# A change to a kernel

A Trainium2 kernel in raw Bass. Each change is traced through the code before it is run; then its result is given, and at the end why.

## The inputs

From the reference program:

~~~python
D_MODEL = 1024
BATCH = 1
SEQ = 2048
DEPTH = 2
DEC_BATCH = 8
DEC_SEQ = 1
PAST_LEN = 2048
PAGE_SIZE = 128
D_MIX = D_MODEL
A_HEADS = 8
A_KV_HEADS = 2
A_HEAD_DIM = 64
A_GROUP = A_HEADS // A_KV_HEADS
A_WIDTH = A_HEADS * A_HEAD_DIM
KV_WIDTH = A_KV_HEADS * A_HEAD_DIM
WINDOW = 128
BLOCK = 128
ROPE_THETA = 10000.0
B_WIDTH = D_MIX // 4
B_HEAD_DIM = 64
B_HEADS = B_WIDTH // B_HEAD_DIM
DECAY_LORA = 32
AAA_LORA = 32
B_SHIFT = 3 * B_WIDTH + DECAY_LORA + AAA_LORA
LNX_EPS = 1e-5 * 8 ** 2
C_WIDTH = D_MIX - A_WIDTH - B_WIDTH
C_BLOCKS = 4
C_BLOCK_DIM = C_WIDTH // C_BLOCKS
CONV_W = 4
LRU_C = 8.0
EPS = 1e-6
IN_SIZES = (A_WIDTH, KV_WIDTH, KV_WIDTH, A_WIDTH, B_SHIFT, B_WIDTH, C_WIDTH, C_WIDTH)
P_IN = sum(IN_SIZES)
IN_OFFSETS = tuple(int(o) for o in np.cumsum(IN_SIZES)[:-1])
B_OFFSETS = (B_WIDTH, 2 * B_WIDTH, 3 * B_WIDTH, 3 * B_WIDTH + DECAY_LORA)
kernel_name = "hymba_swa_rwkv7_rglru_step"
~~~

The reference program's inputs, by name, type and shape:

~~~text
x_prompt: float32 [1, 2048, 1024]
x_sample: float32 [8, 1, 1024]
c_prompt: float32 [1, 1024]
c_sample: float32 [8, 1024]
cache_swa_k: float32 [2, 8, 128, 2, 64]
cache_swa_v: float32 [2, 8, 128, 2, 64]
state_rwkv_shift: float32 [2, 8, 832]
state_rwkv_wkv: float32 [2, 8, 4, 64, 64]
state_lru_conv: float32 [2, 8, 3, 256]
state_lru_h: float32 [2, 8, 256]
norm_pre: float32 [2, 1024]
norm_post: float32 [2, 1024]
w_mod: float32 [2, 1024, 3072]
b_mod: float32 [2, 3072]
w_in: float32 [2, 1024, 2880]
w_out: float32 [2, 1024, 1024]
attn_sinks: float32 [2, 8]
rwkv_mu: float32 [2, 832]
rwkv_w0: float32 [2, 256]
rwkv_w_up: float32 [2, 32, 256]
rwkv_a0: float32 [2, 256]
rwkv_a_up: float32 [2, 32, 256]
rwkv_k_k: float32 [2, 256]
rwkv_k_a: float32 [2, 256]
rwkv_r_k: float32 [2, 4, 64]
rwkv_lnx_w: float32 [2, 256]
rwkv_lnx_b: float32 [2, 256]
lru_conv_w: float32 [2, 4, 256]
lru_conv_b: float32 [2, 256]
lru_gate_a_w: float32 [2, 4, 64, 64]
lru_gate_a_b: float32 [2, 256]
lru_gate_x_w: float32 [2, 4, 64, 64]
lru_gate_x_b: float32 [2, 256]
lru_lambda: float32 [2, 256]
~~~

## The kernel

This version passes the check below. Parts that the changes do not touch are left out, as marked.

~~~python
from contextlib import ExitStack
import numpy as np
import concourse.bass as bass
from concourse import mybir
ALU = mybir.AluOpType
ACT = mybir.ActivationFunctionType
F32 = mybir.dt.float32
BF16 = mybir.dt.bfloat16
AX_X = mybir.AxisListType.X
P = 128
D = 1024
KC = D // P
SEQ = 2048
NT = SEQ // P
DEPTH = 2
B = 8
# ... lines 17 to 20 left out
CH = 64
NCH = P // CH
PAIRS = 2
U = PAIRS * NCH
# ... lines 25 to 28 left out
EPS = 1e-6
# ... lines 30 to 34 left out
PIN = 2880
C_R, C_K, C_V, C_WA, C_KA, C_VA, C_XC, C_Q, C_GB, C_GC, C_GA = (
    0, 256, 512, 768, 832, 960, 1088, 1344, 1856, 2112, 2368)
COLUMNS_IN = {C_VA: 1728, C_XC: 1472, C_Q: 960}
PRM = {}
# ... lines 40 to 53 left out
def DONE(n):
    return n + 2
# ... lines 56 to 98 left out
def AT(step, l):
    steps = next(x for x in (PE_STEPS, ACT_STEPS, DVE_STEPS) if step in x)
    return l * len(steps) + steps.index(step) + 1
DCHUNKS = [(128 * j, 128) for j in range(6)] + [(C_WA, 64), (C_KA, 128)] + [(C_Q + 128 * j, 128) for j in range(4)] + \
    [(C_XC, 128), (C_XC + 128, 128), (C_VA, 128), (C_GB, 128), (C_GB + 128, 128), (C_GC, 128), (C_GC + 128, 128)] + \
    [(C_GA + 128 * j, 128) for j in range(4)]
DGROUPS = ((C_R, 512, (0, 1, 2, 3)), (C_V, 448, (4, 5, 6, 7)), (C_Q, 512, (8, 9, 10, 11)), (C_VA, 384, (14, 12, 13)),
           (C_GB, 512, (15, 16, 17, 18)), (C_GA, 512, (19, 20, 21, 22)))
MODG = 3 * D // 512
MROW, MFOLD = (1, 2, 4, 6, 8, 10), (3, 5, 7, 9, 11, 12)
CG = 32
# ... lines 110 to 112 left out
HEADG = 2 * D // 512
ROWS = HEADG + len(DGROUPS) + 2
# ... lines 115 to 118 left out
def program(nc, d):
    with ExitStack() as ctx:
# ... lines 121 to 124 left out
        Win = sb("w_in", [P, KC, PIN])
# ... lines 126 to 142 left out
        hT = sb("hT", [P, KC, 2, P])
        stA = sb("stA", [P, 512])
        stBC = sb("stBC", [P, 2, 4, P])
        qk = sb("qk", [P, 640])
        rope = sb("rope", [P, 64])
        pB = sb("pB", [P, 7, P + 1])
        xs = sb("xs", [P, 7, P])
        yT = sb("yT", [P, KC, P])
# ... lines 151 to 153 left out
        RB = sb("RB", [P, 1024])
        small = sb("small", [P, 64])
# ... lines 156 to 163 left out
        Q = sb("Q", [P, U, CH])
        RH = sb("RH", [P, PAIRS, HD])
        Ub = sb("Ub", [P, PAIRS, HD])
        S = sb("S", [P, 2, PAIRS, HD])
# ... lines 168 to 175 left out
        xsT = sb("xsT", [P, KC, B])
# ... lines 177 to 186 left out
        stB = stBC[:, 0].rearrange("p c t -> p (c t)")
# ... lines 188 to 198 left out
        smp = {k: sem("d_" + k) for k in SAMPLE_SEMS}
        L = {k: sem("l_" + k) for k in (
            "const", "prm", "win", "win_rk", "win_wka", "win_v", "win_gb", "wout", "wmod0", "wmod1", "wmod2", "wmod3", "wmod4", "wmod5", "mod_mm", "modT_mm", "row_mm", "row_out", "act_head", "mod_act", "x2_in", "mod_out", "gpc", "gp_mm", "g0_mm", "g0_out",
            "gp_out", "sp1", "sp2", "sp3", "settled", "padded", "state", "x_in", "rope_in", "xr_in", "y_out",
            "dve_t", "c_in", "dve_x", "pool_t", "pool_x", "pool_w", "act_t", "dve_l", "zeros", "layer_end", "dve_d")}
# ... lines 204 to 218 left out
        pj = view(23 * B, 23, B)
        dx = view(7 * B, 7, B)
        du, dv1, dkr, dkm, da, dw, dgr, dgi, dth, daa = (view(2 * B, 2, B) for _ in range(10))
        dq1, dq2, dkk, dyv, dbv = (view(2 * B) for _ in range(5))
        Vc = RB[:, :].rearrange("p (b c) -> p b c", b=B)
# ... lines 224 to 236 stand in the diff
        ysp = yT[:, 4:6, :].rearrange("p a t -> p (a t)").rearrange("p (k b) -> p k b", b=CG)
        ys = ysp[:, :, 0:B]
        PTd = yT[:, 1, 0:64]
        Pnd = yT[:, 2, 0:64]
        Vnd = yT[:, 3, :]
# ... lines 242 to 253 left out
        junk2 = stBC[:, :, :, :].rearrange("p a c t -> p (a c) t")
# ... lines 255 to 259 left out
        def con(name):
            o, n = CST[name]
            return cst[:, o:o + n]
# ... lines 263 to 275 stand in the diff
        def _(sp):
            sp.sem_inc(L["y_out"], 16)
# ... lines 278 to 283 left out
            def load_late(first, end):
                for i in range(first, end):
                    b = LATE[i % 6]
                    sp.wait_ge(L["mod_mm"], 4 * HEADG + max(i - 5, 0))
                    if b == 3:
                        sp.wait_ge(L["modT_mm"], 1)
                    sp.dma_start(wlate[b], d["w_mod"][0, 4 * HEADG + i]).then_inc(wmod_in[b], 16)
            def load_w_in(l):
                for name, col, width in WIN_PIECES:
                    c = COLUMNS_IN[col] if col in COLUMNS_IN else col
                    sp.dma_start(Win[:, :, col:col + width], d["w_in"][l][:, :, c:c + width]).then_inc(L[name], 16)
# ... lines 295 to 301 left out
            sp.dma_start(qk[:, 0:384], d["masks"]).then_inc(L["const"], 16)
            for l in range(DEPTH):
# ... lines 304 to 323 left out
                mixed = l < DEPTH - 1
                if l == 0:
# ... lines 326 to 329 left out
                    sp.dma_start(xsT[:, :, :], d["x_s"]).then_inc(smp["x_s"], 16)
# ... lines 331 to 383 left out
                sp.dma_start(d["vo_s"][l], pj[:, 14, :]).then_inc(smp["stored"], 16)
                sp.dma_start(d["shifto_s"][l], pj[:, 0:7, :]).then_inc(smp["stored"], 16)
# ... lines 386 to 394 left out
            sp.dma_start(d["y_s"], xsT[:, :, :]).then_inc(smp["x_s"], 16)
# ... lines 396 to 400 left out
        def _(pe):
# ... lines 402 to 414 left out
            def column_groups(out, lhs, rhs):
                for k in range(KC):
                    c = CG * (k % 4)
                    last = mm(out[c:c + CG, :], lhs[:, k, :], rhs(k), start=k < 4, stop=k >= 4)
                return last
            for l in range(DEPTH):
                def to_channels(buf, row, out, rows, chunks):
                    pe.wait_ge(L["row_out"], row + 1)
                    for start, width, column in chunks:
                        last = mm(out[0:width, column:column + rows], buf[:, start:start + width],
                                  fold[:, 0:rows], start=True, stop=True)
                    return last
                def mod_channels(g):
                    return to_channels(rowbuf[g % 2], g, M0, 1 + B, [(P * j, P, 9 * (4 * g + j)) for j in range(4)])
                def mod_chunks(*qs):
                    for q in qs:
                        g, j = q // 4, q % 4
                        pe.wait_ge(wmod_in[q % NWM], 64 + (q // NWM + 1) * 16)
                        column_groups(MB[g][:, P * j:P * j + P], cnext, lambda k: wnext[q % NWM][:, k, :])\
                            .then_inc(L["mod_mm"], 1)
                def mod_fold(g):
                    pe.wait_ge(L["mod_act"], 3 + MROW[g])
# ... lines 437 to 440 left out
                mixed = l < DEPTH - 1
                if l == 0:
# ... lines 443 to 451 left out
                    mod_channels(HEADG - 1).then_inc(L["modT_mm"], 1)
                    pe.wait_ge(L["const"], 32)
                def late_chunks(g):
                    for j in range(4):
# ... lines 456 to 458 left out
                        column_groups((M5, M4)[g][:, P * j:P * j + P], cpad, lambda k: wlate[b][:, k, :])\
                            .then_inc(L["mod_mm"], 1)
                def late_folds():
                    for g in range(2):
                        pe.wait_ge(L["mod_act"], 2)
                        for j in range(4):
# ... lines 465 to 470 stand in the diff
                        last = mm(GP[l][k // 4][:, P * (k % 4):P * (k % 4) + P],
                                  gpc[:, k, 0:1].to_broadcast([P, P]), ident, start=True, stop=True)
                    last.then_inc(L["gp_mm"], 1)
                def x_lo(m):
                    pe.wait_ge(s["xn_ready"], DONE(m))
                    pe.wait_ge(s["rk_out"], BEFORE(m))
                    for k in range(4):
                        last = T(G0[:, P * k:P * k + P], xa[:, P * k:P * k + P])
# ... lines 479 to 484 left out
                def fill_rk(m, H):
                    pe.wait_ge(s["hT_hi"], DONE(m))
                    pe.wait_ge(s["gbc_out"], BEFORE(m))
# ... lines 488 to 490 left out
                def fill_wka(m, H):
                    pe.wait_ge(s["pT1_act"], BEFORE(m))
                    fill(M0, H, C_WA, 320, range(KC)).then_inc(s["wka_mm"], 1)
                def fill_v(m, H):
# ... lines 495 to 499 left out
                    T(M1[0:64, 256:256 + P], wab[:, :]).then_inc(s["waT_mm"], 1)
                    channels(G1[:, P:2 * P], H, C_V + P, P).then_inc(s["v_mm"], 1)
                def front(m):
# ... lines 503 to 505 left out
                    T(M1[:, P:2 * P], xs[:, 5, :]).then_inc(s["vbT_mm"], 1)
# ... lines 507 to 515 left out
                    mm(M2[:, 0:256], ones, tmp, start=True, stop=True).then_inc(s["kksum_mm"], 1)
                def tile(n, b, ahead, next2):
                    H, Hn = hT[:, :, b, :], hT[:, :, 1 - b, :]
                    def filler(i):
                        j, c = i // 2, 256 * (i // 2 % 2)
                        col = (C_GB if b else C_GA) + P * j
# ... lines 522 to 534 left out
                    channels(G1[:, P:2 * P], H, C_XC + P, P).then_inc(s["xv_mm"], 1)
# ... lines 536 to 542 left out
                    mm(G1[:, 0:256], ones, bonv[:, :], start=True, stop=True).then_inc(s["bonus_mm"], 1)
# ... lines 544 to 566 left out
                    fill(G0, H, C_Q, 512, range(7, KC)).then_inc(s["q_mm"], 1)
# ... lines 568 to 592 left out
                    for u in range(U):
                        last = T(M3[:, P * u:P * u + P], BK[:, u, :, :])
                    last.then_inc(s["btT_mm"], 1)
                    pe.wait_ge(s["gates_ready"], DONE(n))
                    pe.wait_ge(s["q_init"], DONE(n))
# ... lines 598 to 608 stand in the diff
                    last.then_inc(s["qT_mm"], 1)
                    multiply(3)
                    squares(4)
# ... lines 612 to 621 left out
                    scores(0, M3, M4).then_inc(s["s0_mm"], 1)
# ... lines 623 to 678 left out
                    scores(1, M0, M1).then_inc(s["s1_mm"], 1)
# ... lines 680 to 691 left out
                    probs(0, M3, M4).then_inc(s["pT0_mm"], 1)
                    solve(1)
                    pe.wait_ge(s["pn1"], DONE(n))
                    probs(1, M0, M1).then_inc(s["pT1_mm"], 1)
# ... lines 696 to 705 left out
                    if ahead:
                        fill_rk(n + 1, Hn)
# ... lines 708 to 714 stand in the diff
                        last = T(M3[:, P * p:P * p + P], ytm[:, NCH * p:NCH * p + NCH, :])
                    last.then_inc(s["ynT_mm"], 1)
                    if ahead:
# ... lines 718 to 725 stand in the diff
                    pe.wait_ge(s["yB_ready"], DONE(n))
                    def project(h, o):
                        for k in range(KC):
                            last = mm(o[:, :], yT[:, k, :], Wout[:, k, 512 * h:512 * h + 512], start=k == 0,
                                      stop=k == KC - 1)
                        return last
                    pe.wait_ge(L["wout"], (l + 1) * 16)
                    project(0, M5).then_inc(s["o0_mm"], 1)
# ... lines 734 to 757 stand in the diff
                if l == 0:
                    x_lo(0)
                    x_hi(0)
                pe.wait_ge(L["win_rk"], (l + 1) * 16)
                fill_rk(l * NT, hT[:, :, 0, :])
# ... lines 763 to 765 left out
                fill_wka(l * NT, hT[:, :, 0, :])
# ... lines 767 to 787 left out
                    tile(l * NT + 2 * i + 1, 1, True, True)
                tile(l * NT + NT - 2, 0, True, False)
# ... lines 790 to 807 stand in the diff
                for k in range(2):
                    for r, o in zip((slice(0, LORA), slice(LORA, 2 * LORA)), (M0, M1)):
# ... lines 810 to 812 left out
                mm(M2[:, 0:16], ones, dq1[:, :], start=True, stop=True).then_inc(smp["pe"], 1)
# ... lines 814 to 820 left out
                pe.wait_ge(smp["dve"], AT("xs", l))
# ... lines 822 to 827 left out
                mm(M5[:, 64:80], ones, dq2[:, :], start=True, stop=True).then_inc(smp["pe"], 1)
# ... lines 829 to 849 left out
                mm(M0[:, 0:16], ones, dyv[:, :], start=True, stop=True).then_inc(smp["pe"], 1)
                pe.wait_ge(smp["dve"], AT("ysq", l))
                mm(M0[:, 16:32], ones, dq1[:, :], start=True, stop=True).then_inc(smp["pe"], 1)
# ... lines 853 to 855 left out
                T(M5[:, 0:64], Pd[0:64, 0:P], 64).then_inc(smp["pe"], 1)
                pe.wait_ge(smp["dve"], AT("pt", l))
                mm(M2[:, 0:64], Vnd[0:8, :], Pnd[0:8, :], start=True, stop=False, skip_group_check=True)
                for b in range(B):
                    last = mm(M2[:, 8 * b:8 * b + 8], Vc[:, b, :], PTd[:, 8 * b:8 * b + 8], start=False, stop=True,
                              skip_group_check=True)
                last.then_inc(smp["pe"], 1)
                pe.wait_ge(smp["dve"], AT("ys", l))
                for h in range(2):
# ... lines 865 to 871 stand in the diff
                pe.wait_ge(smp["dve"], AT("osq", l))
                for k in range(KC):
                    last = mm(M4[:, 0:B], one, dsq[:, k, :], start=k == 0, stop=k == KC - 1)
                last.then_inc(smp["pe"], 1)
                if mixed:
                    x_hi((l + 1) * NT)
        @block.scalar
        def _(act):
# ... lines 880 to 883 left out
            def load_small(l):
# ... lines 885 to 887 left out
                o, width = PRM["gxb"]
                for i, r in enumerate(half):
# ... lines 890 to 892 left out
                    act.dma_start(gxs[half[1 - i], :], d["prm"][l, r, o:o + width]).then_inc(L["prm"], 16)
# ... lines 894 to 905 left out
            A(mkprev[:, :, :], qk[:, 0:256].rearrange("p (a b) -> p a b", a=2), ACT.Copy).then_inc(L["act_head"], 1)
            A(mk[:, P:2 * P], qk[:, 256:384], ACT.Copy).then_inc(L["act_head"], 1)
            for l in range(DEPTH):
                def x_square(m, junk, i):
                    if i == 1:
                        act.wait_ge(L["x2_in"], (l + 1) * 16)
                    else:
                        act.wait_ge(L["x_in"], (m + 1 - l if i == 0 else m - l) * 16)
                    A(junk, (x2 if i == 1 else xa[:, :]).rearrange("p (k t) -> p k t", k=KC), ACT.Square, accum_out=small[:, 0:1])\
                        .then_inc(s["x_squared"], 1)
# ... lines 916 to 927 left out
                def copy_rk(m):
                    act.wait_ge(s["rk_mm"], DONE(m))
                    act.wait_ge(s["carried"], BEFORE(m))
                    A(pB[:, 0:4, 1:P + 1], G0[:, :].rearrange("p (c t) -> p c t", c=4), ACT.Copy).then_inc(s["rk_out"], 1)
                def copy_wka(m):
                    act.wait_ge(s["wka_mm"], DONE(m))
                    A(qk[:, 512:640], M0[:, 64:192], ACT.Copy)
                    A(wab[:, :], M0[:, 0:64], ACT.Copy).then_inc(s["wka_out"], 1)
                    act.wait_ge(s["window_moved"], BEFORE(m))
                    A(Vt[:, 1, :], M0[:, 192:320], ACT.Copy)
                def copy_v(m):
# ... lines 939 to 941 left out
                    A(pB[:, 4:6, 1:P + 1], G1[:, 0:256].rearrange("p (c t) -> p c t", c=2), ACT.Copy).then_inc(s["pB_ready"], 1)
                def low_rank(m):
                    act.wait_ge(s["xs_ready"], DONE(m))
                    A(tw[0:32, :], xs[0:32, 6, :], ACT.Tanh)
                    A(tw[32:64, :], xs[32:64, 6, :], ACT.Copy).then_inc(s["tw_ready"], 1)
                def late_copy():
                    act.wait_ge(L["modT_mm"], 3)
                    A(modr[:, 16:24, :], M5[:, 0:72].rearrange("p (q b) -> p q b", q=8), ACT.Copy).then_inc(L["mod_act"], 1)
                def decays(m, between=None):
# ... lines 951 to 961 left out
                    A(kkv, M2[:, 0:256], ACT.Sqrt).then_inc(s["kknorm"], 1)
# ... lines 963 to 968 left out
                mixed = l < DEPTH - 1
                def mod_row(g):
                    act.wait_ge(L["mod_mm"], 24 + 4 * (g + 1))
                    A(mrow[g % 2], MB[g][:, :], ACT.Copy).then_inc(L["mod_act"], 1)
                def mod_copy(g):
                    act.wait_ge(L["modT_mm"], 3 + (g + 1))
                    A(modr[:, 4 * g:4 * g + 4, :], MB[g][:, 0:36].rearrange("p (q b) -> p q b", q=4), ACT.Copy)\
                        .then_inc(L["mod_act"], 1)
                def tile(n, b, ahead, next2):
# ... lines 978 to 980 left out
                    if b == 0:
                        act.wait_ge(s["gbc_out"], BEFORE(n))
# ... lines 983 to 998 left out
                    A(qk[:, 0:512], G0[:, :], ACT.Copy).then_inc(s["q_out"], 1)
# ... lines 1000 to 1023 left out
                    A(la2, laa, ACT.Square).then_inc(s["lru_exps"], 1)
                    power(3)
                    act.wait_ge(s["qT_mm"], DONE(n))
                    A(kT[:, P:2 * P], M3[:, 0:P], ACT.Copy)
# ... lines 1028 to 1033 stand in the diff
                    if b == 0:
                        last = A(stBC[:, :, 0:2, :], first, ACT.Copy)
                    else:
                        act.wait_ge(s["o1_mm"], BEFORE(n))
                        last = A(yT[:, 4:6, :], first[:, 1], ACT.Copy)
                        if ahead:
                            last = A(stBC[:, 0, 0:2, :], first[:, 0], ACT.Copy)
                    last.then_inc(s["ga_copied"], 1)
                    power(5)
                    def exps(j, neg, done):
                        act.wait_ge(neg, DONE(n))
                        A(small[:, 40 + 4 * j:44 + 4 * j], small[:, 32 + 4 * j:36 + 4 * j], ACT.Exp)
                        for k in range(4):
                            last = A(Pm[:, j, k, :], Pm[:, j, k, :], ACT.Exp,
                                     bias=small[:, 16 + 4 * j + k:17 + 4 * j + k], scale=SCALE,
                                     accum_out=small[:, 24 + 4 * j + k:25 + 4 * j + k])
# ... lines 1050 to 1059 left out
                    A(PT[:, 0, :, :], M3[:, :].rearrange("p (k q) -> p k q", k=4), ACT.Copy).then_inc(s["pT0_act"], 1)
# ... lines 1061 to 1066 left out
                    else:
                        act.wait_ge(s["gbc_out"], BEFORE(n))
                        A(stBC[:, 1], stBC[:, 1], ACT.Silu).then_inc(s["ga_out"], 1)
# ... lines 1070 to 1072 left out
                    A(PT[:, 0, :, :], M0[:, :].rearrange("p (k q) -> p k q", k=4), ACT.Copy).then_inc(s["pT1_act"], 1)
                    act.wait_ge(s["gbc_mm"], DONE(n))
                    if b == 0:
                        A(stBC[:, 0, 2:4, :], second[:, 0], ACT.Silu).then_inc(s["ga_out"], 1)
# ... lines 1077 to 1081 left out
                    last.then_inc(s["gbc_out"], 1)
# ... lines 1083 to 1087 left out
                    if ahead:
# ... lines 1089 to 1091 left out
                    fused = mixed and not ahead
                    if fused:
                        mod_row(0)
# ... lines 1095 to 1111 stand in the diff
                        mod_row(4)
                        mod_copy(3)
# ... lines 1114 to 1116 left out
                if l == 0:
                    x_square(0, hT[:, :, 1, :], 0)
                    act.wait_ge(L["mod_out"], 1)
                    act.wait_ge(L["zeros"], 1)
                    h_lo(0, hT[:, :, 0, :])
                    h_hi(0, hT[:, :, 0, :])
                    for k in range(DEPTH):
                        act.wait_ge(L["sp1"], k + 1)
                        A(spc[:, k, 1, :], spc[:, k, 0, :], ACT.Exp, scale=-1.0).then_inc(L["sp2"], 1)
                        act.wait_ge(L["sp1"], k + 1)
                        act.wait_ge(L["sp3"], 2 * k + 1)
                        A(spc[:, k, 5, :], spc[:, k, 2, :], ACT.Ln).then_inc(L["sp2"], 1)
                copy_rk(l * NT)
                x_square(l * NT + 1, junk2, 1)
                copy_wka(l * NT)
                copy_v(l * NT)
                def late_row(g):
                    act.wait_ge(L["mod_mm"], 20 + 4 * g)
                    A(hrow[g], (M5, M4)[g][:, :], ACT.Copy).then_inc(L["mod_act"], 1)
                if l == 0:
# ... lines 1137 to 1150 left out
                act.wait_ge(smp["dve"], AT("proj", l))
                A(dsg[:, :, :], pj[:, 15:23, :], ACT.Silu).then_inc(smp["act"], 1)
                act.wait_ge(smp["dve"], AT("xs", l))
# ... lines 1154 to 1163 left out
                A(dkk[:, :], M2[:, 0:16], ACT.Sqrt).then_inc(smp["act"], 1)
# ... lines 1165 to 1180 left out
                A(Pd[0:64, :], M1[0:64, 0:P + 1], ACT.Exp, bias=dm[0:64, 2:3], scale=SCALE,
                  accum_out=dm[0:64, 4:5]).then_inc(smp["act"], 1)
                act.wait_ge(smp["dve"], AT("lru_t", l))
                A(dth[:, :, :], dth[:, :, :], ACT.Sqrt, scale=-1.0).then_inc(smp["act"], 1)
                act.wait_ge(smp["dve"], AT("var", l))
                A(dq2[:, :], dq1[:, :], ACT.Sqrt).then_inc(smp["act"], 1)
# ... lines 1187 to 1193 left out
                A(dr2[:, :], dr1[:, :], ACT.Sqrt).then_inc(smp["act"], 1)
# ... lines 1195 to 1197 left out
        def _(pool):
            for name in POOL_SEMS:
                pool.sem_inc(s[name], TILE_STEPS.get(name, 1))
            tt, ts = nc.gpsimd.tensor_tensor, nc.gpsimd.tensor_scalar
# ... lines 1202 to 1206 left out
            for l in range(DEPTH):
                def x_root(m):
# ... lines 1209 to 1212 left out
                    tt(small[:, 7:8], small[:, 1:2], minus, ALU.pow).then_inc(s["x_root"], 1)
                    xlink.end()
                def tile(n, next2):
# ... lines 1216 to 1224 left out
                    tt(Pm[:, 0], Pm[:, 0], over(small[:, 24:28], 2, 256), ALU.mult).then_inc(s["pn0"], 1)
# ... lines 1226 to 1228 left out
                    tt(Pm[:, 1], Pm[:, 1], over(small[:, 28:32], 2, 256), ALU.mult).then_inc(s["pn1"], 1)
# ... lines 1230 to 1232 left out
                    tt(small[:, 56:60], small[:, 56:60], minus.to_broadcast([P, 4]), ALU.pow).then_inc(s["y_root"], 1)
                    if next2:
                        x_root(n + 2)
                    pool.wait_ge(s["o_squared"], DONE(n))
# ... lines 1237 to 1239 left out
                    tt(small[:, 60:61], small[:, 5:6], minus, ALU.pow).then_inc(s["o_root"], 1)
# ... lines 1241 to 1243 left out
                if l == 0:
                    pool.wait_ge(L["prm"], 32 + 128 + 48)
                    pool.wait_ge(L["mod_act"], 3)
# ... lines 1247 to 1254 left out
        def _(dve):
            for name in DVE_SEMS:
                dve.sem_inc(s[name], TILE_STEPS.get(name, 1))
            tt, stt, ts = nc.vector.tensor_tensor, nc.vector.scalar_tensor_tensor, nc.vector.tensor_scalar
            cp, red, rcp, ms = nc.vector.tensor_copy, nc.vector.tensor_reduce, nc.vector.reciprocal, nc.vector.memset
            ll = Link(dve, L["dve_l"], DVE_L)
            def pad(v):
                dve.wait_ge(L["act_head"], 1)
                ll(ms(v, 0.0))
                cp(v[:, :, 0:1 + B], cT[:, :, :]).then_inc(L["padded"], 1)
# ... lines 1265 to 1277 left out
            def cleared(l):
# ... lines 1279 to 1286 left out
                cp(mk[:, 0:P], mkprev[:, 0, :]).then_inc(L["zeros"], 1)
                dve.wait_ge(L["zeros"], l + 1)
            def x_mean(m, src=xa[:, :]):
                dve.wait_ge(s["x_root"], DONE(m))
                ts(xa[:, :], src, small[:, 7:8], ROOT_D, ALU.mult, ALU.mult).then_inc(s["xn_ready"], 1)
# ... lines 1292 to 1300 left out
            for l in range(DEPTH):
                if l == 0:
                    x_mean(0)
                    for g in range(HEADG):
                        dve.wait_ge(L["mod_mm"], 4 * (g + 1))
                        cp(rowbuf[g % 2], (G0, G1)[g % 2][:, :]).then_inc(L["row_out"], 1)
# ... lines 1307 to 1312 left out
                if l == 0:
                    for k in range(DEPTH):
# ... lines 1315 to 1320 left out
                        ts(spc[:, k, 4, :], spc[:, k, 3, :], 0.0, None, ALU.is_equal).then_inc(L["sp3"], 1)
# ... lines 1322 to 1332 left out
                        ts(spc[:, k, 9, :], spc[:, k, 8, :], -LRU_C, None, ALU.mult).then_inc(L["sp3"], 1)
                        dve.wait_ge(L["sp3"], 2 * k + 2)
                def gains():
                    dve.wait_ge(L["gp_mm"], l + 1)
                    for h in range(2):
                        last = ts(gp[:, 512 * h:512 * h + 512], GP[l][h][:, :], ROOT_D, None, ALU.mult)
# ... lines 1339 to 1341 left out
                mixed = l < DEPTH - 1
                dl.start(l)
# ... lines 1344 to 1359 stand in the diff
                v3 = lambda t: t.rearrange("p (c t) -> p c t", c=2)
                v4 = lambda t: t.rearrange("p (u c) -> p u c", c=CH)
                def token_shift(m):
# ... lines 1363 to 1365 left out
                    tt(xs[:, 0:6, :], pB[:, 0:6, 0:P], pB[:, 0:6, 1:P + 1], ALU.subtract)
                    front(tt(xs[0:64, 6, :], pB[0:64, 6, 0:P], pB[0:64, 6, 1:P + 1], ALU.subtract))
                    front(tt(xs[:, :, :], xs[:, :, :], over(par(l, "mu"), 2, P), ALU.mult))
                    tt(xs[:, 0:6, :], xs[:, 0:6, :], pB[:, 0:6, 1:P + 1], ALU.add)
                    tt(xs[0:64, 6, :], xs[0:64, 6, :], pB[0:64, 6, 1:P + 1], ALU.add).then_inc(s["xs_ready"], 1)
                    dve.wait_ge(s["xs_ready"], DONE(m))
                    cp(pB[:, :, 0:1], pB[:, :, P:P + 1]).then_inc(s["carried"], 1)
# ... lines 1373 to 1377 left out
                    front(nc.vector.tensor_tensor_scan(cum, con("reset"), sgw, 0.0, ALU.mult, ALU.add))
# ... lines 1379 to 1395 left out
                def tile(n, b, ahead, next2):
# ... lines 1397 to 1406 left out
                    for c in range(2):
                        last = ts(lu[:, c, :], xcb[:, c, 0:P], cw[:, c:c + 1], cb[:, c:c + 1], ALU.mult, ALU.add)
# ... lines 1409 to 1412 left out
                                       ALU.mult, ALU.add)
                        link(last)
# ... lines 1415 to 1420 stand in the diff
                    gram = [m[:, :].rearrange("p (u w c) -> p u w c", w=2, c=CH) for m in (M3, M4)]
                    for r, m in zip(half, gram):
                        stt(NW[r, 0], m[lower, :, 0, :], -1.0, over(con("mst")[lower, :], 1, U), ALU.mult, ALU.mult)
                    dve.wait_ge(s["gA_mm"], DONE(n))
                    for r, m in zip(half, (M0, M1)):
                        last = stt(NW[r, 1], m[r, 256:512].rearrange("p (u c) -> p u c", c=CH), -1.0,
                                   over(con("ms")[r, :], 1, U), ALU.mult, ALU.mult)
                    last.then_inc(s["ntn_ready"], 1)
                    dve.wait_ge(s["ntn_ready"], DONE(n))
                    tt(Q[:, :, :], NW[:, 0], over(eye[:, :], 1, U), ALU.add).then_inc(s["q_init"], 1)
# ... lines 1431 to 1457 left out
                    q4 = qk[:, :].rearrange("p (h a f) -> p h a f", a=2, f=HALF)
                    r4 = rot.rearrange("p (h a f) -> p h a f", a=2, f=HALF)
                    tt(r4[:, :, 0, :], q4[:, :, 1, :], over(rope[:, 32:64], 1, 10), ALU.mult)
                    link(tt(r4[:, :, 1, :], q4[:, :, 0, :], over(rope[:, 32:64], 1, 10), ALU.mult))
                    link(tt(qk[:, :].rearrange("p (h f) -> p h f", f=HALF),
# ... lines 1463 to 1468 stand in the diff
                    stt(lth, la2, 1.0, lth, ALU.add, ALU.mult).then_inc(s["lru_t"], 1)
                    product(3)
                    power_T(4)
                    dve.wait_ge(s["lru_root"], DONE(n))
                    ts(lth[:, :, 0:1], lth[:, :, 0:1], flag[:, 0:1], None, ALU.max)
                    link(tt(la2, lgi, lu, ALU.mult))
                    tt(la2, la2, lth, ALU.mult)
                    link(ms(flag[:, :], 0.0))
# ... lines 1477 to 1486 left out
                    def sinks(j, neg):
# ... lines 1488 to 1490 left out
                        tt(small[:, 32 + 4 * j:36 + 4 * j], sk, m4, ALU.subtract).then_inc(neg, 1)
# ... lines 1492 to 1516 left out
                    for c in range(2):
                        last = nc.vector.tensor_tensor_scan(lh[:, c, :], laa[:, c, :], la2[:, c, :], hcar[:, c:c + 1],
# ... lines 1519 to 1524 stand in the diff
                    maxima(1, 0, M0, M1)
                    link(maxima(1, 1, M0, M1))
# ... lines 1527 to 1532 left out
                    cp(PT[:, 1, :, :], M4[:, :].rearrange("p (k q) -> p k q", k=4)).then_inc(s["pT0_dve"], 1)
                    dve.wait_ge(s["pT1_mm"], DONE(n))
                    dve.wait_ge(s["pv0_mm"], DONE(n))
                    cp(PT[:, 1, :, :], M1[:, :].rearrange("p (k q) -> p k q", k=4)).then_inc(s["pT1_dve"], 1)
# ... lines 1537 to 1547 left out
                    red(small[:, 52:56], Q[:, :, :], AX_X, ALU.add).then_inc(s["y_sums"], 1)
# ... lines 1549 to 1554 left out
                    tt(yT[:, 0:4, :], G1[:, :].rearrange("p (c t) -> p c t", c=4),
                       stBC[:, b], ALU.mult).then_inc(s["yA_ready"], 1)
                    cp(kT[:, 0:P], kT[:, P:2 * P])
                    cp(Vt[:, 0, :], Vt[:, 1, :])
                    cp(mk[:, 0:P], mkprev[:, 1, :]).then_inc(s["window_moved"], 1)
                    dve.wait_ge(s["gbc_out"], DONE(n))
                    tt(yT[:, 6:8, :], yT[:, 6:8, :], lh[:, :, :], ALU.mult).then_inc(s["yC_ready"], 1)
# ... lines 1562 to 1570 left out
                    for p in range(PAIRS):
                        last = ts(yb[:, P * p:P * p + P], yb[:, P * p:P * p + P], par(l, "lnw")[:, p:p + 1],
# ... lines 1573 to 1575 left out
                    tt(yT[:, 4:6, :], yT[:, 4:6, :], yb[:, :].rearrange("p (c t) -> p c t", c=2), ALU.mult)\
                        .then_inc(s["yB_ready"], 1)
                    if ahead:
# ... lines 1579 to 1585 stand in the diff
                    dve.wait_ge(L["xr_in"], (n + 1) * 16)
                    tt(ob, ob, xr, ALU.add).then_inc(s["o_ready"], 1)
                    link.end()
# ... lines 1589 to 1594 left out
                cp(stBC[:, 0], M4[:, :].rearrange("p (c t) -> p c t", c=4)).then_inc(L["g0_out"], 1)
# ... lines 1596 to 1598 left out
                    tile(l * NT + 2 * i, 0, True, True)
                    tile(l * NT + 2 * i + 1, 1, True, True)
                tile(l * NT + NT - 2, 0, True, False)
# ... lines 1602 to 1616 stand in the diff
                cw, cb = par(l, "cw"), par(l, "cb")
                dl(tt(du[:, :, :], pj[:, 12:14, :], over(cw[:, 6:8], 2, B), ALU.mult))
# ... lines 1619 to 1622 left out
                cp(dcnew[:, :, 0:2, :], dconv[:, :, 1:3, :])
                signal(cp(dcnew[:, :, 2, :], pj[:, 12:14, :]), "u")
# ... lines 1625 to 1702 left out
                if mixed:
                    dve.wait_ge(L["mod_act"], 3 + MFOLD[5])
# ... lines 1705 to 1707 left out
                for g in range(KV):
                    r = slice(HD * g, HD * g + HD)
                    last = tt(ys[r, 0:4, :], M2[r, 0:64].rearrange("p (b h) -> p h b", h=8)[:, 4 * g:4 * g + 4, :],
                              dsg[r, 4:8, :], ALU.mult)
                signal(last, "ys")
                if mixed:
# ... lines 1714 to 1720 stand in the diff
                dve.wait_ge(smp["pe"], AT("ossq_mm", l))
                signal(ts(dr1[:, :], M4[:, 0:B], 1.0 / D, EPS, ALU.mult, ALU.add), "oms")
                dve.wait_ge(smp["act"], AT("oroot", l))
                dl(rcp(dr2[:, :], dr2[:, :]))
                dl(tt(dh[:, :, :], dh[:, :, :], over(dr2[:, :], 1, KC), ALU.mult))
# ... lines 1726 to 1728 left out
                tt(xsT[:, :, :], xsT[:, :, :], dh[:, :, :], ALU.add).then_inc(L["layer_end"], 1)
                dve.wait_ge(L["layer_end"], l + 2)
def _lay_out(inp):
# ... lines 1732 to 1783 left out
    reset = np.tile((np.arange(256) % CH != 0).astype(f), (P, 1))
# ... lines 1785 to 1834 left out
~~~

## The check

Each version is built for the chip and then run in the instruction-level simulator with its race detector on. The run must end, and the outputs must be finite and agree with the reference within bounds. A version can fail by a data race, a semaphore race, a deadlock, NaN or inf, wrong values, a read of memory that it has not written, or a refusal by the build. The simulator fills memory that was never written with NaN and refuses most reads of bytes that still belong to an earlier tile.

## Change 1, to the kernel above

~~~diff
--- before.py
+++ after.py
@@ -224,13 +224,13 @@
         dS = W1[:, :, :].rearrange("p a b -> p (a b)")
         dT1 = W2[:, :, :].rearrange("p a b -> p (a b)")
         dSw = hT[:, 0:4, :, :].rearrange("p k w t -> p (k w t)")
-        dsq = stA[:, 0:64].rearrange("p (c b) -> p c b", b=B)
-        dhp = Q[:, :, :].rearrange("p u c -> p (u c)").rearrange("p (k b) -> p k b", b=CG)
+        dsq = stBC[:, 0, 0, 0:64].rearrange("p (c b) -> p c b", b=B)
+        dhp = stBC[:, 0, 2:4, :].rearrange("p a t -> p (a t)").rearrange("p (k b) -> p k b", b=CG)
         dh = dhp[:, :, 0:B]
         dsg = stA[:, 128:192].rearrange("p (c b) -> p c b", b=B)
         drq = stA[:, 192:232].rearrange("p (c b) -> p c b", b=B)
         dtw = stA[:, 232:240]
-        dr1, dr2, dm = stA[:, 240:248], stA[:, 248:256], stA[:, 256:264]
+        dr1, dr2, dm = stBC[:, 0, 0, 64:72], stBC[:, 0, 0, 72:80], stA[:, 256:264]
         Pd = stA[:, 264:393]
         dg64 = stA[:, 393:457]
         cpad, cnext = (v.rearrange("p a t -> p (a t)").rearrange("p (k b) -> p k b", b=CG) for v in (yT[:, 6:8, :], xs[:, 4:6, :]))
@@ -263,13 +263,14 @@
         ident = con("ident")
         ones = con("ones")
         rowbuf = [hT[:, 2 * b:2 * b + 2, :, :].rearrange("p k w t -> p (k w t)") for b in range(2)]
-        srow = [xs[:, 0:4, :].rearrange("p k t -> p (k t)"), qk[:, 0:512]]
+        srow = [xs[:, 0:4, :].rearrange("p k t -> p (k t)"), stA[:, :]]
+        orow = [srow[0], qk[:, 0:512]]
         mrow = [W1[:, 2 * h:2 * h + 2, :].rearrange("p a b -> p (a b)") for h in range(2)]
         PS = {k: ctx.enter_context(nc.psum_tensor(k, [P, 512], F32))
               for k in ("G0", "G1", "M0", "M1", "M2", "M3", "M4", "M5")}
         G0, G1, M0, M1, M2, M3, M4, M5 = PS["G0"], PS["G1"], PS["M0"], PS["M1"], PS["M2"], PS["M3"], PS["M4"], PS["M5"]
         HB = (M5, M2)
-        MB = (M0, M1, G0, M2, M0, M1)
+        MB = (M4, M2, G1, M3, M2, G1)
         GP = ((M5, M0), (M1, M2))
         block = ctx.enter_context(nc.Block())
         @block.sync
@@ -465,6 +466,13 @@
                             last = mm(M5[:, 36 * g + 9 * j:36 * g + 9 * j + 9], hrow[g][:, P * j:P * j + P], fold[:, 0:1 + B],
                                       start=True, stop=True)
                         last.then_inc(L["modT_mm"], 1)
+                def sample_rows(g):
+                    col, width, _ = DGROUPS[g]
+                    column_groups((M0, M1)[g % 2][:, 0:width], dhp, lambda k: Win[:, k, col:col + width]).then_inc(L["row_mm"], 1)
+                def sample_channels(g):
+                    first, _, chunks = DGROUPS[g]
+                    return to_channels(srow[g % 2], HEADG + l * (ROWS - HEADG) + g, G0, B,
+                                       [(DCHUNKS[j][0] - first, DCHUNKS[j][1], B * j) for j in chunks])
                 def post_gain():
                     pe.wait_ge(L["gpc"], l + 2)
                     for k in range(KC):
@@ -598,11 +606,19 @@
                     multiply(1)
                     squares(2)
                     filler(1)
+                    if not ahead:
+                        pe.wait_ge(smp["dve"], AT("sq", l))
+                        for k in range(KC):
+                            last = mm(M4[:, 0:B], con("reset")[:, 1:2].to_broadcast([P, P]), dsq[:, k, :], start=k == 0,
+                                      stop=k == KC - 1)
+                        last.then_inc(smp["pe"], 1)
                     multiply(2)
                     squares(3)
                     filler(2)
                     pe.wait_ge(s["rope_ready"], DONE(n))
                     pe.wait_ge(s["bt_out"], DONE(n))
+                    if not ahead:
+                        pe.wait_ge(smp["dve"], AT("ms", l))
                     T(M3[:, 0:P], qk[:, 512:640])
                     for k in range(4):
                         last = T(M4[:, P * k:P * k + P], qk[:, P * k:P * k + P])
@@ -708,7 +724,11 @@
                     fused = mixed and not ahead
                     if fused:
                         pe.wait_ge(L["padded"], 2)
-                        mod_chunks(0, 1, 2, 3, 4, 5)
+                        mod_chunks(0, 1, 2, 3)
+                    if not ahead:
+                        pe.wait_ge(smp["dve"], AT("h", l))
+                        sample_rows(0)
+                        sample_rows(1)
                     pe.wait_ge(s["yn_ready"], DONE(n))
                     pe.sem_inc(L["settled"], 1)
                     for p in range(PAIRS):
@@ -718,8 +738,8 @@
                         fill_wka(n + 1, Hn)
                         fill_v(n + 1, Hn)
                     if fused:
-                        mod_chunks(6, 7)
                         mod_fold(0)
+                        mod_chunks(4, 5, 6, 7)
                     pe.wait_ge(s["yC_ready"], DONE(n))
                     pe.wait_ge(s["s_ready"], STEP(n, 2, 2))
                     pe.wait_ge(s["yA_ready"], DONE(n))
@@ -734,24 +754,32 @@
                     if ahead:
                         front(n + 1)
                     else:
-                        pe.wait_ge(smp["dve"], AT("sq", l))
-                        for k in range(KC):
-                            last = mm(M3[:, 0:B], con("reset")[:, 1:2].to_broadcast([P, P]), dsq[:, k, :], start=k == 0,
-                                      stop=k == KC - 1)
-                        last.then_inc(smp["pe"], 1)
+                        pe.wait_ge(s["gbc_out"], DONE(n))
+                        sample_channels(0)
+                        sample_rows(2)
+                        sample_channels(1)
+                        sample_rows(3)
                     if fused:
-                        pe.wait_ge(s["gbc_out"], DONE(n))
                         mod_chunks(8, 9, 10, 11)
                         mod_fold(1)
-                        mod_chunks(12, 13)
+                        pe.wait_ge(L["mod_act"], MFOLD[0])
                     project(1, M4).then_inc(s["o1_mm"], 1)
+                    if not ahead:
+                        sample_channels(2)
+                        sample_rows(4)
+                        sample_channels(3)
+                        sample_rows(5)
                     if fused:
-                        mod_chunks(14, 15)
+                        mod_chunks(12, 13, 14, 15)
                         mod_fold(2)
-                        pe.wait_ge(L["mod_act"], 3 + MFOLD[0])
+                    if not ahead:
+                        sample_channels(4)
+                        sample_channels(5).then_inc(smp["pe"], 1)
+                    if fused:
+                        pe.wait_ge(L["mod_act"], MFOLD[1])
                         mod_chunks(16, 17, 18, 19)
                         mod_fold(3)
-                        pe.wait_ge(L["mod_act"], 3 + MFOLD[1])
+                        pe.wait_ge(L["mod_act"], MFOLD[2])
                         mod_chunks(20, 21, 22, 23)
                         mod_fold(4)
                         mod_fold(5)
@@ -790,18 +818,6 @@
                 tile(l * NT + NT - 1, 1, False, False)
                 one = con("reset")[:, 1:2].to_broadcast([P, P])
                 pe.wait_ge(s["o1_mm"], BEFORE((l + 1) * NT))
-                pe.wait_ge(smp["dve"], AT("h", l))
-                def proj_channels(g):
-                    first, _, chunks = DGROUPS[g]
-                    return to_channels(srow[g % 2], HEADG + l * (ROWS - HEADG) + g, M1, B, [(DCHUNKS[j][0] - first, DCHUNKS[j][1], B * j) for j in chunks])
-                for g, (col, width, _) in enumerate(DGROUPS):
-                    if mixed and g == 1:
-                        pe.wait_ge(L["mod_act"], 3 + MFOLD[5])
-                    column_groups((G1, G0)[g % 2][:, 0:width], dhp, lambda k: Win[:, k, col:col + width])\
-                        .then_inc(L["row_mm"], 1)
-                    if g > 0:
-                        proj_channels(g - 1)
-                proj_channels(len(DGROUPS) - 1).then_inc(smp["pe"], 1)
                 pe.wait_ge(smp["dve"], AT("proj", l))
                 mm(M5[:, 0:5 * B], dcon("perm"), pj[:, 7:12, :], start=True, stop=True).then_inc(smp["pe"], 1)
                 pe.wait_ge(smp["act"], AT("tw", l))
@@ -865,7 +881,7 @@
                     column_groups((G0, G1)[h], ysp, lambda k: Wout[:, k, 512 * h:512 * h + 512])\
                         .then_inc(L["row_mm"], 1)
                 for h in range(2):
-                    last = to_channels(srow[h], HEADG + l * (ROWS - HEADG) + len(DGROUPS) + h, M3, B, [(P * j, P, B * (4 * h + j)) for j in range(4)])
+                    last = to_channels(orow[h], HEADG + l * (ROWS - HEADG) + len(DGROUPS) + h, M3, B, [(P * j, P, B * (4 * h + j)) for j in range(4)])
                 last.then_inc(smp["pe"], 1)
                 if mixed:
                     x_lo((l + 1) * NT)
@@ -1028,6 +1044,9 @@
                     A(qT[:, :, :], M4[:, :].rearrange("p (c t) -> p c t", c=4), ACT.Copy).then_inc(s["qT_ready"], 1)
                     act.wait_ge(s["lru_t"], DONE(n))
                     A(lth, lth, ACT.Sqrt).then_inc(s["lru_root"], 1)
+                    if not ahead:
+                        act.wait_ge(smp["dve"], AT("ms", l))
+                        A(dr2[:, :], dr1[:, :], ACT.Sqrt).then_inc(smp["act"], 1)
                     power(4)
                     act.wait_ge(s["ga_mm"], DONE(n))
                     first, second = (o[:, :].rearrange("p (j w t) -> p w j t", j=2, w=2) for o in (G1, G0))
@@ -1095,17 +1114,14 @@
                         mod_row(1)
                         mod_copy(0)
                     act.wait_ge(s["o0_mm"], DONE(n))
-                    A(RB[:, 0:512] if ahead else stB, M5[:, :], ACT.Square, accum_out=small[:, 3:4])
+                    A(RB[:, 0:512] if ahead else qk[:, 0:512], M5[:, :], ACT.Square, accum_out=small[:, 3:4])
                     if ahead:
                         decays(n + 1)
-                    else:
-                        act.wait_ge(smp["dve"], AT("ms", l))
-                        A(dr2[:, :], dr1[:, :], ACT.Sqrt).then_inc(smp["act"], 1)
                     if fused:
                         mod_row(2)
                         mod_copy(1)
                     act.wait_ge(s["o1_mm"], DONE(n))
-                    A(RB[:, 512:1024] if ahead else qk[:, 0:512], M4[:, :], ACT.Square, accum_out=small[:, 4:5]).then_inc(s["o_squared"], 1)
+                    A(RB[:, 512:1024] if ahead else yT[:, 0:4, :].rearrange("p k t -> p (k t)"), M4[:, :], ACT.Square, accum_out=small[:, 4:5]).then_inc(s["o_squared"], 1)
                     if fused:
                         mod_row(3)
                         mod_copy(2)
@@ -1344,16 +1360,16 @@
                 def signal(ins, step):
                     ins.then_inc(smp["dve"], 1)
                     dve.wait_ge(smp["dve"], AT(step, l))
-                def sample_input():
-                    dl(ms(dhp, 0.0))
-                    signal(tt(dsq[:, :, :], xsT[:, :, :], xsT[:, :, :], ALU.mult), "sq")
-                    dve.wait_ge(smp["pe"], AT("ssq_mm", l))
-                    signal(ts(dr1[:, :], M3[:, 0:B], 1.0 / D, EPS, ALU.mult, ALU.add), "ms")
+                def sample_scaled():
                     dve.wait_ge(smp["act"], AT("root", l))
                     dl(rcp(dr2[:, :], dr2[:, :]))
                     dl(tt(dh[:, :, :], xsT[:, :, :], over(dr2[:, :], 1, KC), ALU.mult))
                     dl(tt(dh[:, :, :], dh[:, :, :], gs[:, :, 1:1 + B], ALU.mult))
                     signal(tt(dh[:, :, :], dh[:, :, :], mod[:, 0:8, 1:1 + B], ALU.add), "h")
+                def copy_rows():
+                    for g, (_, width, _) in enumerate(DGROUPS):
+                        dve.wait_ge(L["row_mm"], l * (ROWS - HEADG) + (g + 1))
+                        cp(srow[g % 2][:, 0:width], (M0, M1)[g % 2][:, 0:width]).then_inc(L["row_out"], 1)
                 xsk = xs[:, 2:4, :].rearrange("p c t -> p (c t)")
                 xsr = xs[:, 0:2, :].rearrange("p c t -> p (c t)")
                 xsv = xs[:, 4:6, :].rearrange("p c t -> p (c t)")
@@ -1415,6 +1431,9 @@
                     cp(xcb[:, :, 0:3], xcb[:, :, P:P + 3]).then_inc(s["conv_ready"], 1)
                     dve.wait_ge(s["bonus_mm"], DONE(n))
                     tt(bonv[:, :], G1[:, 0:256], xsv, ALU.mult).then_inc(s["bonus_out"], 1)
+                    if not ahead:
+                        dl(ms(dhp, 0.0))
+                        signal(tt(dsq[:, :, :], xsT[:, :, :], xsT[:, :, :], ALU.mult), "sq")
                     dve.wait_ge(s["o_ready"], BEFORE(n))
                     dve.wait_ge(s["gB_mm"], DONE(n))
                     lower, upper = half
@@ -1463,6 +1482,9 @@
                             qk[:, :].rearrange("p (h f) -> p h f", f=HALF), over(rope[:, 0:32], 1, 20), ALU.mult))
                     tt(q4[:, :, 0, :], q4[:, :, 0, :], r4[:, :, 0, :], ALU.subtract)
                     tt(q4[:, :, 1, :], q4[:, :, 1, :], r4[:, :, 1, :], ALU.add).then_inc(s["rope_ready"], 1)
+                    if not ahead:
+                        dve.wait_ge(smp["pe"], AT("ssq_mm", l))
+                        signal(ts(dr1[:, :], M4[:, 0:B], 1.0 / D, EPS, ALU.mult, ALU.add), "ms")
                     product(2)
                     power_T(3)
                     dve.wait_ge(s["lru_exps"], DONE(n))
@@ -1519,6 +1541,8 @@
                                                             ALU.mult, ALU.add)
                     link(last)
                     cp(hcar[:, :].unsqueeze(2), lh[:, :, P - 1:P])
+                    if not ahead:
+                        sample_scaled()
                     if mixed and not ahead:
                         pad(cnext)
                     dve.wait_ge(s["s1_mm"], DONE(n))
@@ -1579,7 +1603,7 @@
                         token_shift(n + 1)
                         operands(n + 1)
                     else:
-                        sample_input()
+                        copy_rows()
                     dve.wait_ge(s["o_root"], DONE(n))
                     stt(ob[:, 0:512], M5[:, :], small[:, 60:61], gp[:, 0:512], ALU.mult, ALU.mult)
                     link(stt(ob[:, 512:1024], M4[:, :], small[:, 60:61], gp[:, 512:1024], ALU.mult, ALU.mult))
@@ -1602,15 +1626,12 @@
                 tile(l * NT + NT - 1, 1, False, False)
                 dve.wait_ge(s["o_ready"], BEFORE((l + 1) * NT))
                 dl(ms(ysp, 0.0))
-                for g, (_, width, _) in enumerate(DGROUPS):
-                    dve.wait_ge(L["row_mm"], l * (ROWS - HEADG) + (g + 1))
-                    cp(srow[g % 2][:, 0:width], (G1, G0)[g % 2][:, 0:width]).then_inc(L["row_out"], 1)
                 dve.wait_ge(smp["in_small"], (l + 1) * 64)
                 dve.wait_ge(smp["pe"], AT("proj_mm", l))
                 dl(ms(pj[:, 6, :], 0.0))
-                cp(pj[0:64, 6, :], M1[0:64, 6 * B:7 * B])
-                cp(pj[:, 0:6, :], M1[:, 0:6 * B].rearrange("p (c b) -> p c b", b=B))
-                signal(cp(pj[:, 7:23, :], M1[:, 7 * B:23 * B].rearrange("p (c b) -> p c b", b=B)), "proj")
+                cp(pj[0:64, 6, :], G0[0:64, 6 * B:7 * B])
+                cp(pj[:, 0:6, :], G0[:, 0:6 * B].rearrange("p (c b) -> p c b", b=B))
+                signal(cp(pj[:, 7:23, :], G0[:, 7 * B:23 * B].rearrange("p (c b) -> p c b", b=B)), "proj")
                 dl(tt(dx[:, :, :], dshift[:, :, :], pj[:, 0:7, :], ALU.subtract))
                 dl(tt(dx[:, :, :], dx[:, :, :], over(par(l, "mu"), 2, B), ALU.mult))
                 signal(tt(dx[:, :, :], dx[:, :, :], pj[:, 0:7, :], ALU.add), "xs")
@@ -1714,7 +1735,7 @@
                     x_mean((l + 1) * NT)
                 for h in range(2):
                     dve.wait_ge(L["row_mm"], l * (ROWS - HEADG) + (len(DGROUPS) + h + 1))
-                    cp(srow[h], (G0, G1)[h][:, :]).then_inc(L["row_out"], 1)
+                    cp(orow[h], (G0, G1)[h][:, :]).then_inc(L["row_out"], 1)
                 dve.wait_ge(smp["pe"], AT("o_mm", l))
                 dl(cp(dh[:, :, :], M3[:, 0:64].rearrange("p (c b) -> p c b", b=B)))
                 signal(tt(dsq[:, :, :], dh[:, :, :], dh[:, :, :], ALU.mult), "osq")
~~~

### Trace

1. Hunks in order.
- Views: `dsq`, `dhp`, `dr1`, `dr2` move from `stA`/`Q` into `stBC[:, 0]`.
- Names: `srow[1]` becomes `stA`; `orow` keeps `qk[:, 0:512]`; `MB` becomes (M4, M2, G1, M3, M2, G1).
- PE: `sample_rows` (M0/M1) and `sample_channels` (G0) are defined.
- PE tile: the square sum goes to M4 in mid-tile; "ms" is awaited before the qT transposes.
- PE tail: the projection groups interleave with `mod_chunks`/`mod_fold`; the `mod_act` waits become `MFOLD[0]`, `MFOLD[1]`, `MFOLD[2]`.
- PE after the tile: the old projection loop goes, with its waits on "h" and on `3 + MFOLD[5]`. The output channels use `orow`.
- ACT: the "root" Sqrt moves after `lru_root`; the squares' junk outputs go to `qk` and `yT[:, 0:4]`.
- DVE: "sq", "ms", "h" move earlier in the last tile; `copy_rows` replaces `sample_input`; `pj` reads G0.

2. The early chain, checked for a cycle. DVE signals "sq" after `bonus_out`, before its waits for the gram. PE waits on "sq" after `multiply(1)`, `squares(2)`, `filler(1)`, then increments `smp["pe"]`. DVE waits for that after `rope_ready`; PE's `rope_ready` wait comes later than its sum. ACT waits `lru_t`, then "ms"; DVE signals "ms" before `lru_t`. DVE waits "root" in `sample_scaled`, past `lru_root`, which ACT increments just before the root. The order of steps on each semaphore stays ssq, proj; root first; sq, ms, h, proj. No cycle.

3. M4 in this chain. DVE reads gram data from M4 in the NW stage, before `q_init`, and again after it, before `g_ready`; PE has waited for both. The sum writes `M4[:, 0:8]`, and its first matmul has `start`. DVE reads it after "ssq_mm". PE's `T(M4...)` comes after `pe.wait_ge(smp["dve"], AT("ms", l))`, which closes the reuse.

4. The sample groups. Group 0 goes to M0 and group 1 to M1, with `row_mm` 1 and 2 above the layer base. DVE copies to `srow[0]` and `srow[1]`, incrementing `row_out`. `sample_channels(0)` waits for `row_out` at HEADG + 1, reads `srow[0]` and writes G0; only then does `sample_rows(2)` rewrite M0. DVE's copy of group 2 over `srow[0]` waits for `row_mm` 3, which PE issues after `sample_channels(0)`; the Trainium skill's tensor engine page says matmuls complete in program order. The last trip is group 5: `row_mm` 6 follows `sample_channels(3)`, and `srow[1]` is free by then. These counts hold. G0 is guarded against ACT's gate reads by `pe.wait_ge(s["gbc_out"], DONE(n))`.

5. Does `copy_rows`, placed before `dve.wait_ge(s["o_root"], ...)`, close a loop? Groups 4 and 5 are issued after `project(1, M4)`, which in turn needs nothing from DVE's o_root stage. ACT needs `o0_mm` and `o1_mm` for the squares, and both come from PE independently of it. No deadlock here.

6. Values of `mod_act`. Layer 0's head gives `late_row(0)`, `late_row(1)` and `late_copy`: 3. The passing code agrees: `mod_fold` waits for `3 + MROW[g]`, and DVE for `3 + MFOLD[5]`. In the fused tile ACT runs `mod_row(0)` = 4, `mod_row(1)` = 5, `mod_copy(0)` = 6, `mod_row(2)` = 7, `mod_copy(1)` = 8, `mod_row(3)` = 9, `mod_copy(2)` = 10. This matches 3 + MROW (4, 5, 7, 9) and 3 + MFOLD (6, 8, 10).

7. What must protect M4 before `project(1, M4)`? `MB[0]` is now M4. `mod_chunks(0..3)` writes it, `mod_row(0)` reads it, `mod_fold(0)` writes channel sums back and increments `modT_mm`, and `mod_copy(0)` reads `MB[0][:, 0:36]`, incrementing `mod_act` to 6. The new guard is `pe.wait_ge(L["mod_act"], MFOLD[0])`, a wait for 3. That value is already reached in the head, so it orders nothing new.

8. Could another wait supply the order? Before the projection PE passes `mod_fold(1)`, whose `pe.wait_ge(L["mod_act"], 3 + MROW[1])` needs 5. That proves `mod_row(1)` complete, while `mod_copy(0)` is the next increment, 6. The `row_out` waits come from DVE, and `copy_rows` on DVE waits only for PE's `row_mm`. `gbc_out` is incremented by ACT before `mod_row(0)`. The visible part of `mod_fold` waits only for 5, and lines 437 to 440 are left out. Nothing printed orders ACT's read of M4 in `mod_copy(0)` before PE's first write of M4 in `project(1, M4)`. The Trainium skill's PSUM page says that a TensorE write and a ScalarE read of one bank and quadrant collide when simultaneous, without arbitration. Here even the columns 0:36 overlap.

9. The two later guards. `mod_chunks(16..19)` writes `MB[4]` = M2, where `mod_copy(1)` reads group 1; that read completes at 8. The guard is `MFOLD[1]` = 5, and `mod_fold(2)` gives only 7. `mod_chunks(20..23)` writes `MB[5]` = G1, where `mod_copy(2)` reads group 2; it completes at 10. The guard is 7, and `mod_fold(3)` gives 9. Each is one increment short, the same pattern as M4.

10. Other banks. M3 for group 3 follows `yB_ready`, after DVE's use of ynT. M2 and G1 for groups 1 and 2 follow the waits on yB and yA. The square's output to `yT[:, 0:4]` follows `o1_mm`, so both projections have read `yT`. `ysp` at `yT[:, 4:6]` is not touched by it. These close.

11. `stBC[:, 0]` at the end of the layer: layer 1's `x_square(17, junk2, 1)` overwrites all of `stBC` on ACT, while DVE may still use `dr2` and `dh` for the output norm. `x2_in` and the W_in loads might order this, but their lines are left out. It stays open and is not needed for the verdict. Hidden lines 1077 to 1081 likewise decide whether the last tile writes `stBC[:, 0, 2:4]` late.

12. Weighing. The semaphore sequence makes progress and the new operands are legal, so neither a hang nor a refusal is expected. The three `mod_act` thresholds lack the head's 3. The first met is `project(1, M4)` against `mod_copy(0)` in layer 0's last tile: the same bank, a read against a write, unordered on the printed lines. A detector should flag that before any wrong value reaches an output. Forecast: a data race in PSUM.

Verdict before the run: it fails with a data race (chance of passing: 4 in 100).

### Result

The version failed with a data race.

~~~text
PsumBankConflict: PSUM bank conflict (core 0): PE WRITE(M4) and the earlier Activation READ(M4) both use PSUM bank 6, partitions 0-31, and nothing orders them: the earlier instruction is Activation instruction #1239 and engine PE is only synchronized with Activation instructions through #1238.
Prior Instruction I-6060 : ACT Activation wait:S[l_modT_mm]>=4 out=[dt.float32@modr_set:[[216, 128], [1, 36]]] in=[dt.float32@M4_set:[[512, 128], [1, 36]], 0, 1, 0] func=ActivationFunctionType.Copy  update:S[l_mod_act]++1
Current Instruction I-2782 :  PE Matmult wait:S[l_mod_act]>=3 out=[dt.float32@M4_set:[[512, 128], [1, 512]]] in=[dt.float32@w_out_set+512:[[8192, 128], [1, 512]], dt.float32@yT_set:[[1024, 128], [1, 128]]] start_tensor_calc=True stop_tensor_calc=False tile_size=(128, 128) tile_position=(0, 0) 
~~~

## Trying a fix

Steps 6 to 9 found it. The PE matmul waiting for `l_mod_act` at 3 is the first of `project(1, M4)`, whose guard is `MFOLD[0]`; Activation instruction #1239 is `mod_copy(0)`, which raises the count to 6. The guards before chunks 16 and 20 lack the same 3.

~~~diff
--- before.py
+++ after.py
@@ -763,5 +763,5 @@
                         mod_chunks(8, 9, 10, 11)
                         mod_fold(1)
-                        pe.wait_ge(L["mod_act"], MFOLD[0])
+                        pe.wait_ge(L["mod_act"], 3 + MFOLD[0])
                     project(1, M4).then_inc(s["o1_mm"], 1)
                     if not ahead:
@@ -777,8 +777,8 @@
                         sample_channels(5).then_inc(smp["pe"], 1)
                     if fused:
-                        pe.wait_ge(L["mod_act"], MFOLD[1])
+                        pe.wait_ge(L["mod_act"], 3 + MFOLD[1])
                         mod_chunks(16, 17, 18, 19)
                         mod_fold(3)
-                        pe.wait_ge(L["mod_act"], MFOLD[2])
+                        pe.wait_ge(L["mod_act"], 3 + MFOLD[2])
                         mod_chunks(20, 21, 22, 23)
                         mod_fold(4)
~~~

The guards become 6, 8 and 10, the counts left by `mod_copy(0)`, `mod_copy(1)` and `mod_copy(2)`, each of which needs only a fold that PE has issued before the guard. ACT reaches `mod_copy(1)` before its `o1_mm` wait, and `mod_copy(2)` after a projection already issued, so no loop is expected. The risk is a second fault hidden behind the first, in the reuse of `stBC`, `stA` or `qk` at the end of the layer. Chance of passing: 77 in 100.

The patched version failed with a data race.

~~~text
RaceCondition: Single-core race (core 0)
WRITE(stBC) without proper synchronization with prior op READ(stBC) which is DVE instruction #2376, but this WRITE is only synchronized with DVE instructions through #2374.
Prior Instruction I-8443 : DVE TensorTensor wait:S[l_dve_d]>=46 out=[dt.float32@stBC_set+256:[[1024, 128], [32, 8], [1, 8]]] in=[dt.float32@stBC_set+256:[[1024, 128], [32, 8], [1, 8]], dt.float32@stBC_set+72:[[1024, 128], [0, 8], [1, 8]]] op=AluOpType.mult  update:S[l_dve_d]++1
Current Instruction I-6154 : ACT Activation wait:S[l_x2_in]>=32 out=[dt.float32@stBC_set:[[1024, 128], [1, 1024]], dt.float32@small_set:[[64, 128], [1, 1]]] in=[dt.float32@kb_set:[[1024, 128], [1, 1024]], 0, 1, 0] func=ActivationFunctionType.Square  update:S[s_x_squared]++1
~~~

### A second try, on top of the first

The first fault is gone; the one that step 11 left open now shows. ACT's Activation waiting for `l_x2_in` at 32 is layer 1's `x_square(l * NT + 1, junk2, 1)`, whose junk covers all of `stBC`. DVE #2376 is layer 0's output multiply of `dh` by `dr2`. ACT is ordered only through #2374, likely the "oms" `ts` that precedes `rcp` and this multiply; its own "oroot" Sqrt needed nothing later. The change set this off by moving `dhp` and `dr2` into `stBC`. ACT has to wait for the last use of `dh`, the add into `xsT`, which increments `layer_end`. DVE waits there for `l + 2`, so layer 0 leaves 2, and layer 1 needs `l + 1`. Waiting at the overwrite keeps the new views.

~~~diff
--- before.py
+++ after.py
@@ -1144,4 +1144,6 @@
                         A(spc[:, k, 5, :], spc[:, k, 2, :], ACT.Ln).then_inc(L["sp2"], 1)
                 copy_rk(l * NT)
+                if l > 0:
+                    act.wait_ge(L["layer_end"], l + 1)
                 x_square(l * NT + 1, junk2, 1)
                 copy_wka(l * NT)
~~~

The add into `xsT` is DVE's last printed use of `dh`, behind the multiply, so a wait for 2 covers every reader of the old views. ACT has already issued its "oroot" Sqrt, and the printed rest of DVE's layer 0 asks nothing later of ACT, so no loop is expected. The base of 1 in `layer_end` rests on left-out lines. Layer 1's unfused tail has yet to run with the new banks and may show a third fault. Chance of passing: 77 in 100.

The patched version passed the check.

The run confirms the second cause and both repairs together, in the simulator's check only; no run was made on a chip, and none tested the M2 and G1 guards alone. The patch cures both faults and keeps the moved views. It gives up the overlap of layer 1's `x_square(l * NT + 1, junk2, 1)` with DVE's end of layer 0. The wait could also stand before `copy_rk(l * NT)`, holding that copy back too. The base of 1 in `layer_end` was inferred over left-out lines, and the passing run bears it out. For the "oms" reading the DVE lines are printed, and they match #2374 to #2376; only ACT's wait before its "oroot" Sqrt is left out.

## Why change 1 failed

The deciding rule, in the message and the Trainium skill's PSUM page, is that two engines must not use one bank and quadrant unordered. Before the change `MB[0]` was M0, so `project(1, M4)` did not meet `mod_copy(0)`. The page says the chip does not arbitrate: reads return wrong data and error 1004 is raised. An early matmul would also replace the modulation values, so a chip is exposed too (not run).

For the second fault the rule is that a junk output is a write like any other, and has to be ordered after the last use of those bytes on another engine. Before the change `dh` lay in `Q` and `dr2` in `stA`, so `junk2` did not touch them.

The trace in hindsight. Steps 6 to 8 decided the first fault. Step 8 allowed for the left-out rest of `mod_fold`; the message settles that nothing there orders the copy. Step 10 is false in "M2 and G1 for groups 1 and 2 follow the waits on yB and yA": `mod_chunks(4, 5, 6, 7)` fills M2 for group 1 before the `yC_ready`, `yA_ready` and `yB_ready` waits, after `yn_ready` and `mod_fold(0)`; only group 2 in G1 follows them. The M2 and G1 faults of step 9 are mended in the patched version, though the message confirms only M4. Step 11 named the second fault and left it open; the first try's run shows that neither `x2_in` nor any left-out line orders ACT after DVE's use of `dh` and `dr2`.

To carry over. When a shared PSUM bank is reassigned, recount each cumulative semaphore wait guarding its reuse, including what earlier phases already added, and see that the wait reaches at least the last reader's own increment, unless another wait already orders the reuse after that reader; when a view moves into a scratch buffer, see that every later junk write over its bytes is ordered after the view's last use.
